# Order of the query tiles in the differential attention: alternating ascending and descending from head to head

A Trainium2 kernel in raw Bass, reviewed for correctness before it was run.

## The reference

~~~python
import math
import jax, jax.numpy as jnp
from jax import lax
import numpy as np
D_MODEL = 1024
BATCH = 1
SEQ = 1024
DEPTH = 2
DEC_BATCH = 8
DEC_SEQ = 1
PAST_LEN = 256
PAGE_SIZE = 128
N_A_LAYERS = DEPTH // 2
N_B_LAYERS = DEPTH - N_A_LAYERS
GROUP_SIZE = 16
N_GROUPS = D_MODEL // GROUP_SIZE
STATE_DIM = 64
N_HEADS = 8
HEAD_DIM = D_MODEL // N_HEADS // 2
ROT_DIM = HEAD_DIM // 4
ROPE_THETA = 500000.0
D_FF = ((8 * D_MODEL // 3 + 255) // 256) * 256
Q_BLOCK = 128
EPS = 1e-5
NEG = -1e30
kernel_name = "yoco_s5_diffattn_step"
def rmsnorm(x, g):
    xf = x.astype(jnp.float32)
    r = lax.rsqrt(jnp.mean(xf * xf, axis=-1, keepdims=True) + EPS)
    return (xf * r * g.astype(jnp.float32)).astype(x.dtype)
def rope_partial(x, pos):
    inv = ROPE_THETA ** (-jnp.arange(0, ROT_DIM, 2, dtype=jnp.float32) / ROT_DIM)
    ang = pos.astype(jnp.float32)[:, None] * inv[None, :]
    cos = jnp.cos(ang)[None, :, None, None, :]
    sin = jnp.sin(ang)[None, :, None, None, :]
    xf = x.astype(jnp.float32)
    half = ROT_DIM // 2
    x1, x2, xp = xf[..., :half], xf[..., half:ROT_DIM], xf[..., ROT_DIM:]
    out = jnp.concatenate([x1 * cos - x2 * sin, x2 * cos + x1 * sin, xp], axis=-1)
    return out.astype(x.dtype)
def swiglu(h, wg, wu, wd):
    return (jax.nn.silu(h @ wg) * (h @ wu)) @ wd
def s5_mixer(u, h0_re, h0_im, a_re, a_im, log_dt, b_re, b_im, c_re, c_im, d, w_ga, w_gb):
    bsz, seqlen, _ = u.shape
    f32 = jnp.float32
    a_re = a_re.astype(f32); a_im = a_im.astype(f32)
    dt = jnp.exp(log_dt.astype(f32))[:, None]
    mag = jnp.exp(dt * a_re)
    ang = dt * a_im
    abar_re = mag * jnp.cos(ang)
    abar_im = mag * jnp.sin(ang)
    den = a_re * a_re + a_im * a_im
    nr = abar_re - 1.0
    ni = abar_im
    f_re = (nr * a_re + ni * a_im) / den
    f_im = (ni * a_re - nr * a_im) / den
    b_re = b_re.astype(f32); b_im = b_im.astype(f32)
    bbar_re = f_re[..., None] * b_re - f_im[..., None] * b_im
    bbar_im = f_re[..., None] * b_im + f_im[..., None] * b_re
    ug = u.astype(f32).reshape(bsz, seqlen, N_GROUPS, GROUP_SIZE)
    bu_re = jnp.einsum("blgh,gph->blgp", ug, bbar_re)
    bu_im = jnp.einsum("blgh,gph->blgp", ug, bbar_im)
    ar = jnp.broadcast_to(abar_re, bu_re.shape)
    ai = jnp.broadcast_to(abar_im, bu_re.shape)
    def combine(e1, e2):
        ar1, ai1, br1, bi1 = e1
        ar2, ai2, br2, bi2 = e2
        return (ar2 * ar1 - ai2 * ai1,
                ar2 * ai1 + ai2 * ar1,
                ar2 * br1 - ai2 * bi1 + br2,
                ar2 * bi1 + ai2 * br1 + bi2)
    acum_re, acum_im, hs_re, hs_im = lax.associative_scan(combine, (ar, ai, bu_re, bu_im), axis=1)
    h0r = h0_re.astype(f32)[:, None]
    h0i = h0_im.astype(f32)[:, None]
    h_re = hs_re + acum_re * h0r - acum_im * h0i
    h_im = hs_im + acum_re * h0i + acum_im * h0r
    y = (jnp.einsum("blgp,ghp->blgh", h_re, c_re.astype(f32))
         - jnp.einsum("blgp,ghp->blgh", h_im, c_im.astype(f32)))
    y = y.reshape(bsz, seqlen, D_MODEL) + d.astype(f32) * u.astype(f32)
    z = jax.nn.gelu(y).astype(u.dtype)
    out = (z @ w_ga) * jax.nn.sigmoid(z @ w_gb)
    return out, h_re[:, -1].astype(h0_re.dtype), h_im[:, -1].astype(h0_im.dtype)
def diff_attention(q, k, v, q_pos, k_pos, lam):
    s = jnp.einsum("bqhcd,bkhcd->bhcqk", q, k, preferred_element_type=jnp.float32) * (HEAD_DIM ** -0.5)
    mask = k_pos[None, :] <= q_pos[:, None]
    s = jnp.where(mask, s, NEG)
    p = jax.nn.softmax(s, axis=-1)
    w = p[:, :, 0] - lam * p[:, :, 1]
    return jnp.einsum("bhqk,bkhe->bqhe", w.astype(v.dtype), v)
def trunk(x, pos, h0_re, h0_im, attend, p):
    bsz, seqlen, _ = x.shape
    new_re, new_im = [], []
    k = v = None
    for layer in range(DEPTH):
        h = rmsnorm(x, p["mix_norm"][layer])
        if layer < N_A_LAYERS:
            i = layer
            y, hr, hi = s5_mixer(h, h0_re[i], h0_im[i], p["ssm_a_re"][i], p["ssm_a_im"][i],
                                 p["ssm_log_dt"][i], p["ssm_b_re"][i], p["ssm_b_im"][i],
                                 p["ssm_c_re"][i], p["ssm_c_im"][i], p["ssm_d"][i],
                                 p["glu_w_a"][i], p["glu_w_b"][i])
            new_re.append(hr)
            new_im.append(hi)
        else:
            j = layer - N_A_LAYERS
            if k is None:
                kv_in = rmsnorm(x, p["kv_norm"])
                k = rope_partial((kv_in @ p["w_k"]).reshape(bsz, seqlen, N_HEADS, 2, HEAD_DIM), pos)
                v = (kv_in @ p["w_v"]).reshape(bsz, seqlen, N_HEADS, 2 * HEAD_DIM)
            q = rope_partial((h @ p["w_q"][j]).reshape(bsz, seqlen, N_HEADS, 2, HEAD_DIM), pos)
            lam_init = 0.8 - 0.6 * math.exp(-0.3 * layer)
            lam = (jnp.exp(jnp.sum(p["lambda_q1"][j].astype(jnp.float32) * p["lambda_k1"][j].astype(jnp.float32)))
                   - jnp.exp(jnp.sum(p["lambda_q2"][j].astype(jnp.float32) * p["lambda_k2"][j].astype(jnp.float32)))
                   + lam_init)
            o = attend(q, k, v, pos, lam)
            o = rmsnorm(o, p["subln"][j]) * (1.0 - lam_init)
            y = o.reshape(bsz, seqlen, D_MODEL) @ p["w_o"][j]
        x = x + y
        x = x + swiglu(rmsnorm(x, p["ffn_norm"][layer]), p["ffn_w_gate"][layer],
                       p["ffn_w_up"][layer], p["ffn_w_down"][layer])
    return rmsnorm(x, p["final_norm"]), k, v, jnp.stack(new_re), jnp.stack(new_im)
def setup_inputs(seed: int = 0) -> dict:
    key = jax.random.key(seed)
    ks = jax.random.split(key, 40)
    nrm = jax.random.normal
    n_pages = PAST_LEN // PAGE_SIZE
    n_used = DEC_BATCH * n_pages
    n_phys = n_used + max(1, n_used // 4)
    hd2 = N_HEADS * 2 * HEAD_DIM
    inp = {}
    inp["x_prompt"] = nrm(ks[0], (BATCH, SEQ, D_MODEL), jnp.float32)
    inp["x_sample"] = nrm(ks[1], (DEC_BATCH, DEC_SEQ, D_MODEL), jnp.float32)
    inp["cache_k"] = nrm(ks[2], (n_phys, PAGE_SIZE, N_HEADS, 2, HEAD_DIM), jnp.float32)
    inp["cache_v"] = nrm(ks[3], (n_phys, PAGE_SIZE, N_HEADS, 2 * HEAD_DIM), jnp.float32)
    inp["state_ssm_re"] = 0.1 * nrm(ks[4], (N_A_LAYERS, DEC_BATCH, N_GROUPS, STATE_DIM), jnp.float32)
    inp["state_ssm_im"] = 0.1 * nrm(ks[5], (N_A_LAYERS, DEC_BATCH, N_GROUPS, STATE_DIM), jnp.float32)
    inp["page_table"] = jax.random.permutation(ks[6], n_phys)[:n_used].reshape(DEC_BATCH, n_pages).astype(jnp.int32)
    inp["mix_norm"] = 1.0 + 0.01 * nrm(ks[7], (DEPTH, D_MODEL), jnp.float32)
    inp["ffn_norm"] = 1.0 + 0.01 * nrm(ks[8], (DEPTH, D_MODEL), jnp.float32)
    inp["kv_norm"] = 1.0 + 0.01 * nrm(ks[9], (D_MODEL,), jnp.float32)
    inp["final_norm"] = 1.0 + 0.01 * nrm(ks[10], (D_MODEL,), jnp.float32)
    inp["ssm_a_re"] = -0.5 + 0.01 * nrm(ks[11], (N_A_LAYERS, N_GROUPS, STATE_DIM), jnp.float32)
    inp["ssm_a_im"] = (math.pi * jnp.arange(STATE_DIM, dtype=jnp.float32)[None, None, :]
                       + 0.01 * nrm(ks[12], (N_A_LAYERS, N_GROUPS, STATE_DIM), jnp.float32))
    inp["ssm_log_dt"] = jax.random.uniform(ks[13], (N_A_LAYERS, N_GROUPS), jnp.float32,
                                           math.log(0.001), math.log(0.1))
    inp["ssm_b_re"] = nrm(ks[14], (N_A_LAYERS, N_GROUPS, STATE_DIM, GROUP_SIZE), jnp.float32) * (2 * GROUP_SIZE) ** -0.5
    inp["ssm_b_im"] = nrm(ks[15], (N_A_LAYERS, N_GROUPS, STATE_DIM, GROUP_SIZE), jnp.float32) * (2 * GROUP_SIZE) ** -0.5
    inp["ssm_c_re"] = nrm(ks[16], (N_A_LAYERS, N_GROUPS, GROUP_SIZE, STATE_DIM), jnp.float32) * STATE_DIM ** -0.5
    inp["ssm_c_im"] = nrm(ks[17], (N_A_LAYERS, N_GROUPS, GROUP_SIZE, STATE_DIM), jnp.float32) * STATE_DIM ** -0.5
    inp["ssm_d"] = nrm(ks[18], (N_A_LAYERS, D_MODEL), jnp.float32)
    inp["glu_w_a"] = nrm(ks[19], (N_A_LAYERS, D_MODEL, D_MODEL), jnp.float32) * D_MODEL ** -0.5
    inp["glu_w_b"] = nrm(ks[20], (N_A_LAYERS, D_MODEL, D_MODEL), jnp.float32) * D_MODEL ** -0.5
    inp["w_q"] = nrm(ks[21], (N_B_LAYERS, D_MODEL, hd2), jnp.float32) * D_MODEL ** -0.5
    inp["w_k"] = nrm(ks[22], (D_MODEL, hd2), jnp.float32) * D_MODEL ** -0.5
    inp["w_v"] = nrm(ks[23], (D_MODEL, hd2), jnp.float32) * D_MODEL ** -0.5
    inp["lambda_q1"] = 0.1 * nrm(ks[24], (N_B_LAYERS, HEAD_DIM), jnp.float32)
    inp["lambda_k1"] = 0.1 * nrm(ks[25], (N_B_LAYERS, HEAD_DIM), jnp.float32)
    inp["lambda_q2"] = 0.1 * nrm(ks[26], (N_B_LAYERS, HEAD_DIM), jnp.float32)
    inp["lambda_k2"] = 0.1 * nrm(ks[27], (N_B_LAYERS, HEAD_DIM), jnp.float32)
    inp["subln"] = 1.0 + 0.01 * nrm(ks[28], (N_B_LAYERS, 2 * HEAD_DIM), jnp.float32)
    inp["w_o"] = nrm(ks[29], (N_B_LAYERS, hd2, D_MODEL), jnp.float32) * hd2 ** -0.5
    inp["ffn_w_gate"] = nrm(ks[30], (DEPTH, D_MODEL, D_FF), jnp.float32) * D_MODEL ** -0.5
    inp["ffn_w_up"] = nrm(ks[31], (DEPTH, D_MODEL, D_FF), jnp.float32) * D_MODEL ** -0.5
    inp["ffn_w_down"] = nrm(ks[32], (DEPTH, D_FF, D_MODEL), jnp.float32) * D_FF ** -0.5
    return inp
def reference(x_prompt, x_sample, cache_k, cache_v, state_ssm_re, state_ssm_im, page_table,
              mix_norm, ffn_norm, kv_norm, final_norm,
              ssm_a_re, ssm_a_im, ssm_log_dt, ssm_b_re, ssm_b_im, ssm_c_re, ssm_c_im, ssm_d,
              glu_w_a, glu_w_b, w_q, w_k, w_v, lambda_q1, lambda_k1, lambda_q2, lambda_k2,
              subln, w_o, ffn_w_gate, ffn_w_up, ffn_w_down):
    p = dict(mix_norm=mix_norm, ffn_norm=ffn_norm, kv_norm=kv_norm, final_norm=final_norm,
             ssm_a_re=ssm_a_re, ssm_a_im=ssm_a_im, ssm_log_dt=ssm_log_dt,
             ssm_b_re=ssm_b_re, ssm_b_im=ssm_b_im, ssm_c_re=ssm_c_re, ssm_c_im=ssm_c_im, ssm_d=ssm_d,
             glu_w_a=glu_w_a, glu_w_b=glu_w_b, w_q=w_q, w_k=w_k, w_v=w_v,
             lambda_q1=lambda_q1, lambda_k1=lambda_k1, lambda_q2=lambda_q2, lambda_k2=lambda_k2,
             subln=subln, w_o=w_o, ffn_w_gate=ffn_w_gate, ffn_w_up=ffn_w_up, ffn_w_down=ffn_w_down)
    def attend_prompt(q, k, v, pos, lam):
        bsz, seqlen = q.shape[0], q.shape[1]
        nb = seqlen // Q_BLOCK
        qb = jnp.moveaxis(q.reshape(bsz, nb, Q_BLOCK, N_HEADS, 2, HEAD_DIM), 1, 0)
        pb = pos.reshape(nb, Q_BLOCK)
        ob = lax.map(lambda a: diff_attention(a[0], k, v, a[1], pos, lam), (qb, pb))
        return jnp.moveaxis(ob, 0, 1).reshape(bsz, seqlen, N_HEADS, 2 * HEAD_DIM)
    pos_p = jnp.arange(SEQ, dtype=jnp.int32)
    h0_p = jnp.zeros((N_A_LAYERS, x_prompt.shape[0], N_GROUPS, STATE_DIM), state_ssm_re.dtype)
    y_prompt, k_prompt, v_prompt, ssm_re_prompt, ssm_im_prompt = trunk(
        x_prompt, pos_p, h0_p, h0_p, attend_prompt, p)
    dec_b = x_sample.shape[0]
    n_pages = page_table.shape[1]
    past_len = n_pages * PAGE_SIZE
    past_k = cache_k[page_table].reshape(dec_b, past_len, N_HEADS, 2, HEAD_DIM)
    past_v = cache_v[page_table].reshape(dec_b, past_len, N_HEADS, 2 * HEAD_DIM)
    def attend_sample(q, k, v, pos, lam):
        k_all = jnp.concatenate([past_k.astype(k.dtype), k], axis=1)
        v_all = jnp.concatenate([past_v.astype(v.dtype), v], axis=1)
        k_pos = jnp.arange(past_len + q.shape[1], dtype=jnp.int32)
        return diff_attention(q, k_all, v_all, pos, k_pos, lam)
    pos_s = PAST_LEN + jnp.arange(DEC_SEQ, dtype=jnp.int32)
    y_sample, k_sample, v_sample, ssm_re_sample, ssm_im_sample = trunk(
        x_sample, pos_s, state_ssm_re, state_ssm_im, attend_sample, p)
    return (y_prompt, y_sample, k_prompt, v_prompt, ssm_re_prompt, ssm_im_prompt,
            k_sample, v_sample, ssm_re_sample, ssm_im_sample)
_drawn_inputs = setup_inputs
def setup_inputs(seed=0):
    import zlib
    import numpy as np
    out = dict(_drawn_inputs(seed))
    spreads = {}
    factors = {'mix_norm': 5.482,
     'ffn_norm': 5.882,
     'kv_norm': 21.031,
     'final_norm': 33.244,
     'ssm_a_re': 16.05,
     'lambda_q1': 5.705,
     'lambda_k1': 8.0,
     'subln': 64.0,
     'lambda_k2': 2.887}
    for name, (base, spread) in spreads.items():
        noise = np.random.default_rng([zlib.crc32(name.encode()), seed]).standard_normal(out[name].shape)
        drawn = base * np.exp(spread * noise) if base else spread * noise
        out[name] = __import__('jax').numpy.asarray(drawn.astype(out[name].dtype))
    for name, factor in factors.items():
        out[name] = (out[name] * factor).astype(out[name].dtype)
    return out
~~~

## The kernel before

This version passed the check below.

Parts that the change does not touch are left out, as marked.

~~~python
import math
from contextlib import ExitStack
import numpy as np
import concourse.bass as bass
from concourse import mybir
F32 = mybir.dt.float32
F32R = mybir.dt.float32r
BF16 = mybir.dt.bfloat16
I32 = mybir.dt.int32
ALU = mybir.AluOpType
ACT = mybir.ActivationFunctionType
AXX = mybir.AxisListType.X
AXY = mybir.AxisListType.XY
ds = bass.ds
P = 128
DM = 1024
KT = DM // P
SEQ = 1024
NS = 8
T = SEQ + NS
NC = 3
CW = T // NC
TB = CW // 4
DFF = 2816
FT = DFF // P
NIT = FT // 2
NH = 8
HC = 16
HD = 64
ROT = 16
EPS = 1e-5
PAGE = 128
NPG = 2
NG = 64
ST = 64
L = 8
NB = SEQ // L
PAIRS = NG // 2
PARTS = 4
PP = PAIRS // PARTS
GP = NG // PARTS
KQ = KT // PARTS
NW = 9
NJ, NI = 16, 8
NN = NW + NJ + NI
BW = NS + NB
HW_ = NS + 1 + NB
UW = 2 * NS + NB
XCH = 8
LAM_INIT = 0.8 - 0.6 * math.exp(-0.3)
TWO_PI = 2.0 * math.pi
MAGIC = 12582912.0
# ... lines 53 to 56 left out
SIN_SCALE = 6.283185
PI_SCALE = 3.1415925
HALF_PI = 1.57079625
ZN = 32
N_UNITS = 2 * KT + 2 * (3 * FT) + 3 * KT + KT
SEG1 = 108
U_GLU, U_FFN0 = 0, 2 * KT
U_KVQ = U_FFN0 + 3 * FT
U_O = U_KVQ + 3 * KT
U_FFN1 = U_O + KT
GL0, DN0, OP0 = 3, 8, 6
FIRST = [(t, n) for n in range(NC) for t in range(2)]
HK = KT // 2
HW2 = HK * P
U_DOWN = (U_FFN0 + 2 * FT, U_FFN1 + 2 * FT)
STEPS = ("P1", "P5", "P6", "G1", "V1", "P2", "P7", "G2", "V2", "P4", "P3")
STEPS1 = ("P1", "P5", "G1", "V1", "P6", "P2", "P7", "G2", "V2", "P4", "P3")
STEPS0 = ("P1", "P5", "P2", "P6", "G1", "V1", "P7", "G2", "V2", "P4", "P3")
SLOTS = ("S1", "S2", "A11", "A21", "S3", "A12", "A22", "S4")
FREED = {"S1": "P5", "S2": "P6", "A11": "G1", "A21": "V1", "S3": "P7", "A12": "G2", "A22": "P4", "S4": "P3"}
NSTEP = len(STEPS)
SKIP_USED, SKIP_HI = 2 * FT - 1, 2 * FT
AT_QT, AT_SC, AT_W, AT_OT, AT_CP = range(1, 6)
# ... lines 80 to 85 left out
def build(nc, d):
    ctx = ExitStack()
    with ctx:
# ... lines 89 to 100 left out
        def sem(name):
            return ctx.enter_context(nc.semaphore(name))
        X_AT = top[0]
        X = place("X", [P, KT, T], F32)
        RAW_AT = top[0]
# ... lines 106 to 127 left out
        STMP_AT = top[0]
# ... lines 129 to 138 left out
        ACT_AT = top[0]
        act_hi = place("act_hi", [P, KT, T], F32R)
        act_lo = place("act_lo", [P, KT, T], F32R)
        HID_AT = top[0]
        hid_hi = place("hid_hi", [P, 2, 2, T], F32R)
        hid_lo = place("hid_lo", [P, 2, 2, T], F32R)
        MISC_AT = top[0]
        END = nc.sbuf_usable_end
# ... lines 147 to 149 left out
        R = place("R", [P, T], F32, misc)
# ... lines 151 to 158 left out
        Z = nc.alloc_sbuf_tensor_at("Z", [P, KT, T], F32, offset=HID_AT)
        Y = nc.alloc_sbuf_tensor_at("Y", [P, KT, T], F32, offset=ACT_AT)
# ... lines 161 to 166 left out
        BPAD_AT = rx[0]
        b_in = place("b_in", [P, 2, PAIRS, 16], F32, rx)
        bpad = nc.alloc_sbuf_tensor_at("bpad", [P, 2, 2, PP, 2, 16], F32, offset=BPAD_AT)
        HI_AT, LO_AT = RAW_AT + 16384, RAW_AT + 2 * 16384
# ... lines 171 to 173 left out
        LOW_AT = ACT_AT + KT * T * 4
# ... lines 175 to 188 left out
        H = place("H", [P, 2, PP, HW_], F32, rx)
# ... lines 190 to 193 left out
        RT = place("RT", [P, PP, 2, P], F32, rb)
# ... lines 195 to 215 left out
        E = place("E", [P, 2, PP, NB], F32, ra)
# ... lines 217 to 241 left out
        O = nc.alloc_sbuf_tensor_at("O", [P, NH, KT, P], F32, offset=HID_AT)
# ... lines 243 to 262 left out
        pair = [ctx.enter_context(nc.psum_tensor(f"pair{i}", [P, 1024], F32)) for i in range(4)]
# ... lines 264 to 306 left out
        a_vt, a_v, a_s, a_max, a_exp, a_mix = (sem(x) for x in ("a_vt", "a_v", "a_s", "a_max", "a_exp", "a_mix"))
        a_rho, a_tr, a_wt, a_o, a_oc, a_sq, a_rd = (sem(x) for x in ("a_rho", "a_tr", "a_wt", "a_o", "a_oc", "a_sq", "a_rd"))
        on_sum, on_std, on_tr, on_hi, on_lo = (sem(x) for x in ("on_sum", "on_std", "on_tr", "on_hi", "on_lo"))
        d_smp, d_qrow, d_qout = (sem(x) for x in ("d_smp", "d_qrow", "d_qout"))
# ... lines 311 to 318 left out
        passed = sem("passed")
        y_done, y_out = sem("y_done"), sem("y_out")
        y_scaled, y_last = sem("y_scaled"), sem("y_last")
        y_rows = d["y_t"].rearrange("(k p) t -> p k t", p=P)
        block = ctx.enter_context(nc.Block())
        n_const = [0, 0]
        slots = [(tt % 4, tt in (0, 1, KT, KT + 1)) for tt in range(3 * KT)]
        n_out = [16 * sum(1 for s, r in slots if s == x and not r) for x in range(4)]
        n_qk = [16 * sum(1 for s, r in slots[:2 * KT] if s == x and not r) for x in range(4)]
        def bc(ap, axis, shape):
            return ap.unsqueeze(axis).to_broadcast(shape)
        def by_bank(ap, w):
            return ap.rearrange("p (g b s) -> p g b s", g=2, s=64)[:, :, 0:w // 64]
        def by_key(ap):
            return ap.rearrange("p (b g s) -> p g b s", g=2, s=64)
        def by_step(ap):
            return ap.rearrange("p (i s b) -> p s i b", s=L, b=P // L)
        def by_place(ap):
            return ap.rearrange("p (s i b) -> p s i b", s=L, b=P // L)
        def cs(n):
            return slice(n * CW, (n + 1) * CW)
        def settle(eng):
            eng.sem_inc(passed, 1)
        class Chain:
            def __init__(self, eng, own, base=0, settle=False):
                self.eng, self.own, self.base, self.n, self.settle = eng, own, base, 0, settle
            def add(self, ins):
                self.n += 1
                ins.then_inc(self.own, 1)
            def sync(self):
                self.eng.wait_ge(self.own, self.base + self.n)
                if self.settle:
                    settle(self.eng)
            def step(self, ins):
                self.add(ins)
                self.sync()
        def has_values(v):
            return v % KT in (2, 3, 4, 5) and v // KT + 1 < NH
        HALF = SEQ // 2
        def quadrants(f, b):
            u = (U_FFN0, U_FFN1)[f] + 2 * b
            a1, a2 = w_raw[:, u % 4, :], w_raw[:, (u + 1) % 4, :]
            return {"A11": a1[:, 0:HW2], "A12": a1[:, HW2:], "A21": a2[:, 0:HW2], "A22": a2[:, HW2:]}
        def slot_of(f, name):
            at = SLOTS.index(name)
            r, c = (U_DOWN[f] + at // 2) % 4, at % 2 * HW2
            return w_hi[:, r, c:c + HW2], w_lo[:, r, c:c + HW2]
        def wait_slot(eng, f, b, name):
            if b:
                eng.wait_ge(st_step, past(FT * f + b - 1, FREED[name]))
            else:
                at, u0 = SLOTS.index(name), (U_FFN0, U_FFN1)[f]
                eng.wait_ge(w_used, u0 - 4 + at // 2 + 2 - f * SKIP_USED)
        def wait_units(eng, f, b):
            u = (U_FFN0, U_FFN1)[f] + 2 * b
            for x in (u, u + 1):
                eng.wait_ge(w_in[x % 4], x // 4 * 16 + 16)
        T_HI = {2: (0, 1, 2, 3), 3: (10, 11, 12, 13), 4: (22, 23, 8, 9)}
        T_LO = {2: (4, 5, 6, 7), 3: (14, 15, 16, 17), 4: (18, 19, 20, 21)}
        def t_raw(x, k):
            return mixed_f[:, T_LO[x][k], :]
        def t_one(k):
            return mixed_f[:, T_HI[4][k], :]
        first_tile = sq[:].rearrange("p n t -> p (n t)")
        def hid_loads(f, i):
            return 16 * (f * (NIT + 1) // 2 + i // 2 + 1 + i % 2)
        def attention_steps(eng, step):
            for v in range(NH * KT):
                step(v, v // KT, KT - 1 - v % KT)
        def store_part(eng, q):
            eng.dma_start(d["z"][q].rearrange("s h g b -> (s h) g b"), zblk[:, :, NS:BW]).then_inc(z_out, 16)
            eng.dma_start(d["zn"][q], zblk[0:16, :, 0:NS]).then_inc(z_out, 16)
        def load_part(eng, q):
            for k in range(KQ):
                eng.dma_start(Z[:, KQ * q + k, 0:SEQ].rearrange("p (s b) -> p s b", s=L),
                              d["z"][q].rearrange("s (k h) g b -> k (h g) s b", k=KQ)[k]).then_inc(z_in[q], 16)
            eng.dma_start(Z[:, KQ * q:KQ * q + KQ, SEQ:T], d["zn"][q].rearrange("(k h) g b -> (h g) k b", k=KQ)
                          ).then_inc(z_in[q], 16)
        ACT_BLOCKS = (L - 3, L - 1)
        def load_blocks(eng, q, n):
            for g2 in range(2):
                eng.dma_start(TMs[q % 2][16 * n:16 * n + 16, :, g2, (L - 1 - n) * 16:P],
                              Kc[16 * g2:16 * g2 + 16, :, 0:(n + 1) * 16]).then_inc(t_in, 16)
        @block.sync
        def _(sp):
            def const(dst, src, late=1):
                n_const[late] += 16
                sp.dma_start(dst, src).then_inc(const_in if late else const0_in, 16)
            const(a_in[:], d["s_abc"], 0)
            const(nvec[:], d["c_nvec"], 0)
            for dst, src in ((b_in, "s_b"), (gb, "s_gb"), (c_in, "s_c")):
                sp.dma_start(dst[:], d[src]).then_inc(b_loaded, 16)
            for j in range(XCH):
                g0 = (j % 2) * (GP // 2)
                sp.dma_start(ublk[j // 2][:, g0:g0 + GP // 2, :], d["x_b"][:, j * (GP // 2):(j + 1) * (GP // 2), :]
                             ).then_inc(xb_in[j], 16)
                if j == 0:
                    sp.dma_start(blk1[:], d["c_blk"]).then_inc(blk_in, 16)
                    const(ident[:], d["c_ident"])
                    const(negid[:], d["c_negid"])
                    const(d32[:], d["s_d"])
                    const(delta[:], d["c_delta"])
                    const(h0[:], d["s_h0"])
            const(ones[:], d["c_ones"])
            const(gains[:], d["gains"])
# ... lines 424 to 699 left out
        def _(act):
# ... lines 701 to 713 left out
            def rows_of_chunks(v):
                for n in range(NC):
                    act.wait_ge(nm_bc, 3 * v + n + 1)
                    a.activation(R[:, cs(n)], bank[5 + n][:, 0:CW], ACT.Copy).then_inc(nm_r, 1)
            def row(v, n):
                act.wait_ge(nm_bc, 3 * v + n + 1)
                a.activation(R[:, cs(n)], bank[6][:, 0:CW], ACT.Copy).then_inc(nm_r, 1)
            def high(w, g, first, last):
                for i in range(first, last):
                    n, k = i // KT, i % KT
                    a.activation(act_hi[:, k, cs(n)], X[:, k, cs(n)], ACT.Copy, scale=gains[:, g, k:k + 1]).then_inc(at_hi, 1)
            def slot_high(f, b, name):
                wait_slot(act, f, b, name)
                n4, hi = 4 * (FT * f + b), slot_of(f, name)[0]
                if name in ("A11", "A21", "A12", "A22"):
                    wait_units(act, f, b)
                    a.activation(hi, quadrants(f, b)[name], ACT.Copy).then_inc(st_hi_a, 1)
                else:
                    n = int(name[1])
                    act.wait_ge(st_sum, n4 + n)
                    src = stmp[:] if n <= 2 else quadrants(f, b)["A11" if n == 3 else "A12"]
                    a.activation(hi, src, ACT.Copy).then_inc(st_hi_s, 1)
            def mixed_high(f, x, ks, w=None):
                for k in ks:
                    act.wait_ge(cb_raw, 16 * f + {2: (5, 6, 11, 12), 3: (9, 10, 15, 16), 4: (7, 8, 13, 14)}[x][k])
                    if x == 4:
                        act.wait_ge(at_lo, 24 * w + 8 + k + 1)
                    a.activation(mixed[:, T_HI[x][k], :], t_raw(x, k), ACT.Copy).then_inc(cb_hi, 1)
            def first_product(B):
                act.wait_ge(st_step, past(B, "P1"))
                if B:
                    act.wait_ge(st_ev, 8 * B - 1)
                a.activation(tmp[:, 3, :], bank[5 * (B % FT) % 8][:, 0:CW], ACT.Copy).then_inc(st_p1, 1)
            def silu(B, n):
                x = gates[B % 2][:, n, :]
# ... lines 749 to 756 left out
            def norm_into_blocks(f, v, w, g, before, chunk):
                before(0)
                for k in range(HK):
                    a.activation(t_raw(3, k), X[:, k, cs(1)], ACT.Copy, scale=gains[:, g, k:k + 1]).then_inc(cb_copy, 1)
                before(1)
                before(2)
# ... lines 763 to 771 left out
                for k in range(HK):
                    act.wait_ge(cb_raw, 16 * f + k + 1)
                    a.activation(act_hi[:, k, cs(1)], t_one(k), ACT.Copy).then_inc(at_hi, 1)
                slot_high(f, 0, "A12")
                mixed_high(f, 2, (2, 3))
# ... lines 777 to 809 left out
            def first_high(f, t):
                act.wait_ge(hid_in[1 - t], hid_loads(f, 1 - t) - 16 * (1 - t))
                act.wait_ge(st_step, past(FT * f + FT - 1, "P6"))
                a.activation(hid_hi[:, 0, t, :], first_tile if t == 0 else hid_raw[0][:, 1, :], ACT.Copy).then_inc(hid_hi_s, 1)
            def hidden_high(f, i):
                act.wait_ge(hid_in[i % 2], hid_loads(f, i))
# ... lines 816 to 819 left out
                for t in range(2):
                    a.activation(hid_hi[:, i % 2, t, :], hid_raw[i % 2][:, t, :], ACT.Copy).then_inc(hid_hi_s, 1)
            def ffn(f):
                for b in range(FT):
# ... lines 824 to 843 left out
            def table(q, step):
                CB, SB = CBs[q % 2], SBs[q % 2]
# ... lines 846 to 865 left out
            def padded(q):
# ... lines 867 to 871 left out
                for g2 in range(2):
                    rows = slice(64 * g2, 64 * g2 + 64)
                    last = a.activation(bpad[rows, q % 2, :, :, g2, :], bbar[rows, :, q * PP:q * PP + PP, :], ACT.Copy)
                last.then_inc(s5_bp, 1)
            def turned(q):
                if q:
                    act.wait_ge(s5_vs, q)
                for r in range(4):
                    act.wait_ge(s5_t, 4 * q + r + 1)
                    a.activation(RT[:, 2 * r:2 * r + 2, :, :].rearrange("p a c n -> p (a c n)"),
                                 bank[4 + r], ACT.Copy).then_inc(s5_rt, 1)
            def initial(q):
                if q == 0:
# ... lines 885 to 887 left out
                a.activation(H[:, :, :, 0:NS],
                             h0[:, :, q * PP:q * PP + PP, :], ACT.Copy).then_inc(s5_h0, 1)
            def samples(q):
                act.wait_ge(s5_vs, q + 1)
                a.activation(hs[:, :, q * PP:q * PP + PP, :],
                             bank[7][:, 0:2 * PP * NS].rearrange("p (x a b) -> p x a b", x=2, b=NS), ACT.Copy
                             ).then_inc(s5_vsc, 1)
            def kernel_copy(q):
                if q:
                    act.wait_ge(t_in, 256 * q)
                for r in range(2):
                    act.wait_ge(s5_k, 2 * q + r + 1)
                    a.activation(Kc[:, 4 * r:4 * r + 4, :].rearrange("p a n -> p (a n)"), bank[4 + r][0:32, :], ACT.Copy
                                 ).then_inc(s5_kc, 1)
            def kernel_rows(q):
# ... lines 903 to 929 left out
            def z_high(k):
                act.wait_ge(z_in[k // 2], 48)
                a.activation(by_step(act_hi[:, k, 0:SEQ]), by_place(Z[:, k, 0:SEQ]), ACT.Copy).then_inc(z_hi, 1)
            def z_samples(q):
                act.wait_ge(z_in[q], 48)
                ks = slice(KQ * q, KQ * q + KQ)
                a.activation(act_hi[:, ks, SEQ:T], Z[:, ks, SEQ:T], ACT.Copy).then_inc(zs_hi, 1)
            def weight_high(u):
                act.wait_ge(w_in[u], 16)
                act.wait_ge(s5_t, 4 * PARTS)
                a.activation(w_hi[:, u, :], w_raw[:, u, :], ACT.Copy).then_inc(w_hi_done, 1)
            for q in range(PARTS):
                if q + 1 < PARTS:
# ... lines 943 to 989 left out
            def norm_at_end():
                for q in range(24):
# ... lines 992 to 997 left out
                    if q >= 16:
                        k = q - 16
                        a.activation(X[:, k, cs(2)], X[:, k, cs(2)], ACT.Copy, scale=gains[:, 5, k:k + 1]
                                     ).then_inc(y_scaled, 1)
                root(4, 2)
# ... lines 1003 to 1026 left out
            act.wait_ge(s5_small, 5)
            a.activation(lamt[:, 2:4], lamt[:, 0:2], ACT.Exp).then_inc(smp_act, 1)
            def rows_of(x):
                return x.rearrange("a m j t -> m a j t")
            for tt in range(3 * KT - 2):
                if tt == KT - 2:
                    for n in range(NC):
                        act.wait_ge(kv_ready, 3 * KT // 2 - 3 + n + 1)
                        high(2, 4, n * KT, n * KT + KT)
                slot, rot = slots[tt]
                which, m = (rows_of(d["qt"]), rows_of(d["kt"]), d["vt"])[tt // KT], tt % KT
                if not rot:
                    act.wait_ge(kv_evicted, max(6 * (tt // 2) + 6, 12))
                    act.dma_start(which[m], stage[:, slot, :]).then_inc(kv_out[slot], 16)
                if m == 2 and tt // KT != 2:
                    act.wait_ge(kv_roped, 1 + tt // KT)
                    for x in range(2):
                        act.dma_start(which[x], roped[:, x, :]).then_inc(rope_out, 16)
                if tt == KT + 2:
                    act.wait_ge(smp_pe, AT_QT)
                    a.activation(qrow[:].rearrange("b c m j -> b m c j"),
                                 pair[3][0:NS, :].rearrange("b (m c j) -> b m c j", m=8, c=HC), ACT.Copy
                                 ).then_inc(d_qrow, 1)
                    act.wait_ge(d_qrow, 1)
                    act.dma_start(d["qrow"], qrow[:].rearrange("b c m j -> b (c m j)")).then_inc(d_qout, 16)
            def last_values():
                for tt in (3 * KT - 2, 3 * KT - 1):
                    act.wait_ge(kv_evicted, 9 * KT)
                    act.dma_start(d["vt"][tt % KT], stage[:, slots[tt][0], :]).then_inc(kv_out[slots[tt][0]], 16)
            def v_rows():
                act.wait_ge(a_vt, 1)
                a.activation(vtok[:, 0].rearrange("p b e -> p (b e)"), pair[2][:], ACT.Copy).then_inc(a_v, 1)
            def evict(v):
                act.wait_ge(a_tr, v + 1)
                if v >= 2:
                    act.wait_ge(a_o, v - 1)
                n = (KT - v % KT) * P
                a.activation(wT[:, v % 2, 0:n], pair[2][:, 0:n], ACT.Copy).then_inc(a_wt, 1)
            def out(v):
                act.wait_ge(a_o, v + 1)
                if v == 0:
                    for x in range(4):
                        act.wait_ge(kv_out[x], n_out[x])
                if has_values(v):
                    j, par = 2 * (v % KT) - 4, (v // KT + 1) % 2
                    a.activation(vtok[:, par, j:j + 2, :], bank[6 + v % 2][:, P:3 * P].rearrange("p (b e) -> p b e", b=2),
                                 ACT.Copy).then_inc(a_v, 1)
                a.activation(O[:, v // KT, KT - 1 - v % KT, :], bank[6 + v % 2][:, 0:P], ACT.Copy).then_inc(a_oc, 1)
            def out_squares(h):
                act.wait_ge(a_oc, KT * h + KT)
                if h:
                    act.wait_ge(a_rd, h)
                a.activation(osq[:], O[:, h], ACT.Square).then_inc(a_sq, 1)
            def step(v, h, i):
                w = (i + 1) * 64
                at = KT * h + i
                for x in range(2):
                    act.wait_ge(a_max, v * 2 + (x + 1))
                    if v >= 2:
                        act.wait_ge(a_mix, v - 1)
                    if v == 0 and x == 0:
                        act.wait_ge(kv_ready, 3 * (3 * KT // 2))
                    a.activation(by_key(prob[:, v % 2, x, 0:2 * w]), by_bank(pair[x][:], w), ACT.Exp, bias=nmx[:, v % 2, x:x + 1],
                                 accum_out=sums[:, x, at:at + 1]).then_inc(a_exp, 1)
                if v == 0:
                    last_values()
                    v_rows()
                if v >= 2:
                    evict(v - 2)
                if v >= 3:
                    out(v - 3)
                if h and v % KT == 2:
                    out_squares(h - 1)
                if v == 53:
                    rms(0, 48, 1)
                    act.wait_ge(smp_dve, AT_SSQ)
                    a.activation(oS2[:], oS2[:], ACT.Sqrt, scale=1.0 / P, bias=eps_t[:]).then_inc(smp_act, 1)
                if v == 6:
                    act.wait_ge(smp_dve, AT_S2)
                    a.activation(p2[:], bank[5][:, 0:2 * P + 1], ACT.Exp, bias=dsc[:, 0:1], accum_out=dsc[:, 1:2]
                                 ).then_inc(smp_act, 1)
                if v == 7:
                    act.wait_ge(smp_pe, AT_W)
                    a.activation(wtok[:].rearrange("p a b -> p (a b)"), bank[5][:, 0:192], ACT.Copy).then_inc(smp_act, 1)
            def rms(first, last, summed):
                act.wait_ge(on_sum, summed)
# ... lines 1113 to 1118 left out
            act.wait_ge(smp_dve, AT_FIN)
            a.activation(act_hi[:, :, SEQ:T].rearrange("p h b -> p b h"), oS[:], ACT.Copy).then_inc(smp_act, 1)
            def head_high(h):
                for x in range(2):
                    act.wait_ge(on_tr, 2 * h + x + 1)
                    a.activation(act_hi[:, h, x * HALF:(x + 1) * HALF], bank[6 + x], ACT.Copy, scale=gsub[:]).then_inc(on_hi, 1)
            head_high(0)
            out_squares(NH - 1)
# ... lines 1127 to 1143 left out
        def _(dve):
# ... lines 1145 to 1258 left out
            def block(f, b, late=None, last=None):
# ... lines 1260 to 1263 left out
                G, U = gates[B % 2], tmp
# ... lines 1265 to 1460 left out
            def sines(q):
                SB = SBs[q % 2]
# ... lines 1463 to 1488 left out
            def states(q):
                pr = slice(q * PP, q * PP + PP)
                CB, SB = CBs[q % 2], SBs[q % 2]
# ... lines 1492 to 1597 left out
                z_low(k)
            z_samples(3)
            def glu(m, n):
                dve.wait_ge(gl_sig, m * 3 + (n + 1))
                tt(tmp[:, n, :], bank[2 * n][:, 0:CW], gate[:, n, :], ALU.mult).then_inc(gl_mul, 1)
                dve.wait_ge(gl_mul, m * 3 + (n + 1))
                x = X[:, ds(m, 1), cs(n)].rearrange("p o t -> p (o t)")
                tt(x, x, tmp[:, n, :], ALU.add).then_inc(gl_done, 1)
                dve.wait_ge(nm_add, m * 3 + (24 + n - 2))
                add_square(1, m * 3 + n, n)
            clear_sums(1)
            c.step(v_.tensor_scalar(ngain[:], gains[:, 2:4, :], -1.0, None, ALU.mult))
            for n in range(NC):
                dve.wait_ge(x_in[n], 16)
            with dve.Fori(0, KT - 2) as m:
                for n in range(NC):
                    glu(m, n)
            def down(f, i):
                for q in range(24):
                    dve.wait_ge(dn_ready, 264 * f + 24 * i + q + 1)
                    x = X[:, q % 8, cs(q // 8)]
                    tt(x, x, bank[(6 + q) % 8][:, 0:CW], ALU.add).then_inc(dn_added, 1)
                    if i == 0 and q == 11:
                        hidden_low(f, 1)
            def ffn(f):
                for b in range(1, FT):
                    block(f, b)
                for i in range(NIT - 1 - f):
                    down(f, i)
                    if i + 2 < NIT:
                        hidden_low(f, i + 2)
            norm_into_blocks(0, 1, 0, 2, lambda n: glu(KT - 2, n), lambda n: glu(KT - 1, n))
            ffn(0)
            norm_behind_down(0, 2, 1, 1)
            def row_max(v, x):
                dve.wait_ge(a_s, v * 2 + (x + 1))
                w = (KT - v % KT) * 64
                v_.tensor_reduce(nmx[:, v % 2, x:x + 1], pair[x].rearrange("p (g n) -> p g n", g=2)[:, :, 0:w], axis=AXY, op=ALU.max,
                                 negate=True).then_inc(a_max, 1)
            seen = [0, 0, 0, 0]
            KEY_STEPS = range(19, 19 + 2 * NS, 2)
            for kvq_tile in range(3 * KT):
                p = kvq_tile // 2
                if kvq_tile % 2 == 0 and p >= 2:
                    dve.wait_ge(d_smp, kvq_tile - 2)
                    for x in range(2):
                        dve.wait_ge(kv_out[slots[kvq_tile + x][0]], seen[slots[kvq_tile + x][0]])
                    for n in range(NC):
                        if kvq_tile == 3 * KT - 2 and n == NC - 1:
                            row_max(0, 0)
                            row_max(0, 1)
                        dve.wait_ge(kv_ready, 3 * p + n + 1)
                        evict(n, 2 * n, slots[kvq_tile][0], HD ** -0.5 if kvq_tile < KT else 1.0)
                        if kvq_tile == KT - 2:
                            low(2, 4, n * KT, n * KT + KT)
                        if 3 * p + n in KEY_STEPS:
                            key_products(KEY_STEPS.index(3 * p + n))
                dve.wait_ge(kv_evicted, max(6 * p + 6, 12))
                m, keep = kvq_tile % KT, (qS, kS, vS)[kvq_tile // KT]
                slot = slots[kvq_tile][0]
                if not slots[kvq_tile][1]:
                    seen[slot] += 16
                if slots[kvq_tile][1]:
                    if m == 0:
                        continue
                    x1, x2 = stage[:, slots[kvq_tile - 1][0], :], stage[:, slot, :]
                    dve.wait_ge(rope_in, 32)
                    dve.wait_ge(rope_out, 32 * (kvq_tile // KT))
                    c.add(tt(roped[:, 0, :], x1, cosr[:], ALU.mult))
                    c.step(tt(rtmp[:], x2, sinr[:], ALU.mult))
                    c.step(tt(roped[:, 0, :], roped[:, 0, :], rtmp[:], ALU.subtract))
                    c.add(tt(roped[:, 1, :], x2, cosr[:], ALU.mult))
                    c.step(tt(rtmp[:], x1, sinr[:], ALU.mult))
# ... lines 1671 to 1757 left out
            DECODE = {5: sample_max, 6: sample_probs, 8: lambda: sample_weights(0), 9: lambda: sample_weights(1),
# ... lines 1759 to 1801 left out
        def _(pe):
# ... lines 1803 to 2009 left out
            def block(f, b, w, beside):
                B = FT * f + b
# ... lines 2012 to 2147 left out
                        down_tile(bank[q % 6][:, 0:CW], u, i, q)
                for b in range(FT):
                    block(f, b, w, {} if b else first_chunks)
                for i in range(NIT - 1 - f):
                    down(i)
                if f:
                    down_two(U_DOWN[f] + 2 * (NIT - 2), NIT - 2)
                else:
                    down_last(U_DOWN[f] + 2 * (NIT - 1), NIT - 1)
            ffn(0, 0, first_chunks, 2)
            def projections(x, w, beside={}):
                pe.wait_ge(w_split, U_KVQ + x + 2)
                for n in range(NC):
                    if w:
                        pe.wait_ge(at_lo, 24 * w + 8 * n + 8)
                    pe.wait_ge(kv_evicted, 3 * (x - 2) + 2 * n + 2)
                    pair_of_units(n, U_KVQ + x, kv_ready, beside)
            pe.wait_ge(dn_added, DN0 + 264)
            first_pairs(U_KVQ, 1, kv_evicted, lambda s: 2 * s + 2, kv_ready,
                        {(1, 0): lambda: sums(2, 0, 8), (1, 1): lambda: spread(2, 0), (2, 1): lambda: sums(2, 1, 16),
                         (3, 1): lambda: spread(2, 1), (4, 1): lambda: sums(2, 2, 24), (5, 0): lambda: spread(2, 2)})
            for x in range(4, 3 * KT - 2, 2):
                projections(x, 2 if x == KT else 0)
                if x == KT:
                    pe.wait_ge(d_smp, KT)
                    for m in range(KT):
                        last = t_.transpose(pair[3][0:NS, m * P:(m + 1) * P], qS[:, m, :], ident[:])
                    last.then_inc(smp_pe, 1)
            def values():
                pe.wait_ge(hd_in[0], 144)
                for kb in range(KT):
                    last = t_.transpose(pair[2][:, kb * P:(kb + 1) * P], vT[:, 0, kb * P:(kb + 1) * P], ident[:])
                    if kb == 0:
                        last.then_inc(w_used, 1)
                last.then_inc(a_vt, 1)
            def scores(v, x):
                h, i = v // KT, KT - 1 - v % KT
                par = h % 2
                if v % KT == 0:
                    pe.wait_ge(hd_in[par], 144 * (h // 2 + 1))
                if v:
                    pe.wait_ge(a_exp, v * 2 + (x - 1))
                w = (i + 1) * 64
                for g in range(2):
                    rows = slice(64 * g, 64 * g + 64)
                    mm(bank[2 * x + g][:, 0:w], (qd[par] if h else qd_first)[rows, x, i * P:(i + 1) * P], kh[rows, par, x, 0:w], True, False)
                for g in range(2):
                    rows = slice(64 * g, 64 * g + 64)
                    last = mm(bank[2 * x + g][:, w - 64:w], identb[rows, :], maskb[rows, :], False, True)
                last.then_inc(a_s, 1)
            def outputs(v):
                h, i = v // KT, KT - 1 - v % KT
                if v == 0:
                    pe.wait_ge(d_qrow, 1)
                pe.wait_ge(a_wt, v + 1)
                pe.wait_ge(a_v, 4 * h + 1)
                if v >= 2:
                    pe.wait_ge(a_oc, v - 1)
                for kb in range(i + 1):
                    last = mm(bank[6 + v % 2][:, 0:P], wT[:, v % 2, kb * P:(kb + 1) * P],
                              vtok[:, h % 2, kb, :], kb == 0, kb == i)
                if has_values(v):
                    pe.wait_ge(hd_in[(h + 1) % 2], 144 * ((h + 1) // 2 + 1))
                    for j in range(2):
                        kb = 2 * (v % KT) - 4 + j
                        last = t_.transpose(bank[6 + v % 2][:, (j + 1) * P:(j + 2) * P], vT[:, (h + 1) % 2, kb * P:(kb + 1) * P],
                                            ident[:])
                last.then_inc(a_o, 1)
            def turn(v):
                pe.wait_ge(a_mix, v + 1)
                if v == 8:
                    pe.wait_ge(smp_act, AT_WC)
                if v in (16, 24, 32, 40):
                    pe.wait_ge(d_row, v // 2 - 4)
                if v == 48:
                    pe.wait_ge(smp_dve, AT_SSQ)
                if v:
                    pe.wait_ge(a_wt, v)
                else:
                    pe.wait_ge(a_v, 1)
                for kb in range(KT - v % KT):
                    last = t_.transpose(pair[2][:, kb * P:(kb + 1) * P], wmix[:, v % 2, kb * P:(kb + 1) * P],
                                        ident[:])
                last.then_inc(a_tr, 1)
            def step(v, h, i):
                if v + 1 < NH * KT:
                    scores(v + 1, 0)
                    scores(v + 1, 1)
                if v >= 1:
                    turn(v - 1)
                if v == 5:
                    sample_scores()
                if v % KT in (5, 6) and 1 <= h <= 4:
                    sample_values(2 * h - 2 + v % KT - 5)
                if v == 45:
                    sample_turn()
                if v == 46:
                    sample_sums()
                if v >= 2:
                    outputs(v - 2)
                if v == 7:
                    sample_mix()
            def sample_scores():
                pe.wait_ge(d_red, 2 * NS + 1)
                pe.wait_ge(smp_dve, AT_NEW)
                for j in range(NPG):
                    t_.transpose(bank[5][:, j * P:(j + 1) * P], stok[:, j, :], ident[:])
                mm(bank[5][:, 2 * P:2 * P + 1], newl[:].rearrange("p b c -> p (b c)"), ones[:, 0:1], True, True
                   ).then_inc(smp_pe, 1)
            def sample_mix():
                pe.wait_ge(smp_dve, AT_P2N)
                for j in range(NPG):
                    mm(bank[5][:, j * 64:(j + 1) * 64], p2[:, j * P:(j + 1) * P], pairsel[:], True, True)
                mm(bank[5][:, 128:192], wnew[:], pairsel[:], True, True).then_inc(smp_pe, 1)
            def sample_values(b):
                pe.wait_ge(d_wp, 2)
                for j in range(NPG):
# ... lines 2265 to 2290 left out
            def head_half(h, x):
# ... lines 2292 to 2294 left out
                else:
                    pe.wait_ge(a_oc, NH * KT)
                for i in range(4):
                    last = t_.transpose(bank[6 + x][:, i * P:(i + 1) * P], O[:, h, 4 * x + i, :], ident[:])
# ... lines 2299 to 2344 left out
def constants():
# ... lines 2346 to 2365 left out
    return {
        "c_nvec": np.tile(nvec, (P, 1)),
# ... lines 2368 to 2371 left out
        "c_delta": np.tile(np.eye(16, dtype=f), (2, 1)),
# ... lines 2373 to 2377 left out
        "c_eye8": np.tile(np.eye(NS, dtype=f).reshape(1, 64), (P, 1)),
# ... lines 2379 to 2396 left out
def kernel(x_prompt, x_sample, cache_k, cache_v, state_ssm_re, state_ssm_im, page_table,
# ... lines 2398 to 2446 left out
    for name, a in arrays.items():
        feed[name] = np.ascontiguousarray(a)
        d[name] = nc.dram_tensor(name, a.shape, mybir.dt.from_np(a.dtype), kind="ExternalInput").ap()
    for name, shape in outs.items():
        d[name] = nc.dram_tensor(name, shape, F32, kind="ExternalOutput").ap()
    for name, shape in scratch.items():
        d[name] = nc.dram_tensor(name, shape, F32, kind="Internal").ap()
# ... lines 2454 to 2468 left out
~~~

## The change

The attention loop used to walk the eight causal query tiles of every head from the widest to the narrowest. A new helper `tile_of(v)` makes even heads walk upwards and odd heads downwards, so neighbouring heads meet at tiles of equal width and the pipelined engines see a smoother load. Every width, score slice, transpose count, eviction size and output index is now derived from `tile_of(v)`. The step numbering and all semaphore counts stay as they were.

~~~diff
--- before.py
+++ after.py
@@ -351,8 +351,10 @@
                     settle(self.eng)
             def step(self, ins):
                 self.add(ins)
                 self.sync()
+        def tile_of(v):
+            return v % KT if v // KT % 2 == 0 else KT - 1 - v % KT
         def has_values(v):
             return v % KT in (2, 3, 4, 5) and v // KT + 1 < NH
         HALF = SEQ // 2
         def quadrants(f, b):
@@ -383,9 +385,9 @@
         def hid_loads(f, i):
             return 16 * (f * (NIT + 1) // 2 + i // 2 + 1 + i % 2)
         def attention_steps(eng, step):
             for v in range(NH * KT):
-                step(v, v // KT, KT - 1 - v % KT)
+                step(v, v // KT, tile_of(v))
         def store_part(eng, q):
             eng.dma_start(d["z"][q].rearrange("s h g b -> (s h) g b"), zblk[:, :, NS:BW]).then_inc(z_out, 16)
             eng.dma_start(d["zn"][q], zblk[0:16, :, 0:NS]).then_inc(z_out, 16)
         def load_part(eng, q):
@@ -1059,9 +1061,9 @@
             def evict(v):
                 act.wait_ge(a_tr, v + 1)
                 if v >= 2:
                     act.wait_ge(a_o, v - 1)
-                n = (KT - v % KT) * P
+                n = (tile_of(v) + 1) * P
                 a.activation(wT[:, v % 2, 0:n], pair[2][:, 0:n], ACT.Copy).then_inc(a_wt, 1)
             def out(v):
                 act.wait_ge(a_o, v + 1)
                 if v == 0:
@@ -1070,9 +1072,9 @@
                 if has_values(v):
                     j, par = 2 * (v % KT) - 4, (v // KT + 1) % 2
                     a.activation(vtok[:, par, j:j + 2, :], bank[6 + v % 2][:, P:3 * P].rearrange("p (b e) -> p b e", b=2),
                                  ACT.Copy).then_inc(a_v, 1)
-                a.activation(O[:, v // KT, KT - 1 - v % KT, :], bank[6 + v % 2][:, 0:P], ACT.Copy).then_inc(a_oc, 1)
+                a.activation(O[:, v // KT, tile_of(v), :], bank[6 + v % 2][:, 0:P], ACT.Copy).then_inc(a_oc, 1)
             def out_squares(h):
                 act.wait_ge(a_oc, KT * h + KT)
                 if h:
                     act.wait_ge(a_rd, h)
@@ -1630,9 +1632,9 @@
             ffn(0)
             norm_behind_down(0, 2, 1, 1)
             def row_max(v, x):
                 dve.wait_ge(a_s, v * 2 + (x + 1))
-                w = (KT - v % KT) * 64
+                w = (tile_of(v) + 1) * 64
                 v_.tensor_reduce(nmx[:, v % 2, x:x + 1], pair[x].rearrange("p (g n) -> p g n", g=2)[:, :, 0:w], axis=AXY, op=ALU.max,
                                  negate=True).then_inc(a_max, 1)
             seen = [0, 0, 0, 0]
             KEY_STEPS = range(19, 19 + 2 * NS, 2)
@@ -2180,9 +2182,9 @@
                     if kb == 0:
                         last.then_inc(w_used, 1)
                 last.then_inc(a_vt, 1)
             def scores(v, x):
-                h, i = v // KT, KT - 1 - v % KT
+                h, i = v // KT, tile_of(v)
                 par = h % 2
                 if v % KT == 0:
                     pe.wait_ge(hd_in[par], 144 * (h // 2 + 1))
                 if v:
@@ -2195,9 +2197,9 @@
                     rows = slice(64 * g, 64 * g + 64)
                     last = mm(bank[2 * x + g][:, w - 64:w], identb[rows, :], maskb[rows, :], False, True)
                 last.then_inc(a_s, 1)
             def outputs(v):
-                h, i = v // KT, KT - 1 - v % KT
+                h, i = v // KT, tile_of(v)
                 if v == 0:
                     pe.wait_ge(d_qrow, 1)
                 pe.wait_ge(a_wt, v + 1)
                 pe.wait_ge(a_v, 4 * h + 1)
@@ -2224,9 +2226,9 @@
                 if v:
                     pe.wait_ge(a_wt, v)
                 else:
                     pe.wait_ge(a_v, 1)
-                for kb in range(KT - v % KT):
+                for kb in range(tile_of(v) + 1):
                     last = t_.transpose(pair[2][:, kb * P:(kb + 1) * P], wmix[:, v % 2, kb * P:(kb + 1) * P],
                                         ident[:])
                 last.then_inc(a_tr, 1)
             def step(v, h, i):
~~~

## The check

The check is the build for the chip, then a run in the instruction-level simulator with its race detector on. The run must end, and the outputs must be finite and agree with the reference within bounds. The ways it can end:

A. it passes
B. a data race: two accesses to the same memory (SBUF, PSUM or DRAM) that nothing orders, a PSUM bank conflict among them
C. a semaphore race: a wait that different increments can meet, or an increment or clear that is not ordered with a wait and can change what the wait sees
D. deadlock or hang: instructions wait on each other for ever, whether the build finds the cycle, the simulator stops, or the run times out
E. NaN or inf turns up in an output or on the way
F. wrong values: finite, but they differ from the reference by more than the check allows
G. a read of memory that was never written or still holds another tile's data, or an access out of bounds
H. the build refuses the kernel: no space, an operand or instruction that the hardware rules do not allow, or a check of the builder such as low-precision accumulation
I. the chip stops the program with an error

## The review, before the run

The step count stays at 64; only the tile width belonging to each step moves. Counts come first, then everything that depended silently on which steps are narrow.

**Consistency of the index.** `row_max`, `scores`, `evict`, `out`, `outputs`, `turn` and `attention_steps` all use `tile_of`. For a given v, the widths written to `pair[x]`, reduced, exponentiated, transposed and evicted agree. The DVE mixing body is not shown, but it receives `i` through `attention_steps`. For i=0, w=64 and the mask matmul covers columns 0:64, which the `True` matmul has just written. Safe.

**Semaphores.** `a_s`, `a_max`, `a_exp`, `a_mix`, `a_tr`, `a_wt`, `a_o` and `a_oc` are incremented once per v or per (v, x), independent of width. No wait is starved and no new cycle appears.

**Score banks 0–3.** `scores(v, x)` waits `a_exp >= 2v + x - 1`, which is the exp of v-1 on the same x. Safe.

**Values.** `outputs` waits `a_v >= 4h+1`, so all eight value blocks are present before any tile of the head. Safe for either order.

**O and its squares.** `out_squares(h)` waits for all eight tiles of the head. The first write still waits on `kv_out`. Safe as far as shown.

**Banks 6 and 7.** `outputs` uses columns 0:P and the value transposes use P:3P, still chosen by v. Safe.

**pair[2], which is banks 4 and 5.** This deserves the least trust. `turn(v)` writes blocks 0..i into `pair[2]`; blocks 4 and up lie in bank 5. The decode work borrows bank 5 at fixed steps: `sample_scores` at PE step 5, the `p2` exp at ACT step 6, `sample_mix` at PE step 7 and the `wtok` copy at ACT step 7.

In the old order, steps 4 to 7 had i = 3, 2, 1, 0. Those transposes stayed inside bank 4, so bank 5 was free until `turn(8)`, which is guarded by `pe.wait_ge(smp_act, AT_WC)`. In the new order head 0 ascends, so steps 4 to 7 have i = 4, 5, 6, 7 and all of them use bank 5.

- PE step 5: `turn(4)` writes block 4 to bank 5 columns 0:128. `sample_scores` then transposes into bank 5 columns 0:256. Its only waits are `d_red` and `smp_dve >= AT_NEW`. `evict(4)` reads `pair[2][:, 0:640]` only at ACT step 6, so the attention weights can be overwritten before they are copied.
- PE step 6: `turn(5)` writes blocks 4 and 5, bank 5 columns 0:256. Its waits are `a_mix >= 6` and `a_wt >= 5`. The latter is met by `evict(4)`, which ACT issues before the `p2` activation reading `bank[5][:, 0:2 * P + 1]`. Nothing makes `turn(5)` wait for `p2`, and `p2` waits only on `AT_S2`, not on `a_tr >= 6`. PE writes and ACT reads the same bytes of one bank without order.
- PE step 7: `turn(6)` writes bank 5 columns 0:384, and `sample_mix` overwrites columns 0:192 before `evict(6)` at ACT step 8.

The `turn(5)`/`p2` pair stays unordered however DVE orders `sample_max` against the next `row_max`. The Trainium skill's PSUM page says that a TensorE write and a ScalarE access to one bank and quadrant must be kept apart by a semaphore.

`sample_values` runs at `v % KT in (5, 6)` of heads 1 to 4, and the `d_row` guards sit at `turn` 16, 24, 32 and 40. This points to the same borrowing, now exposed in ascending heads 2 and 4.

The values would also be wrong, but the race detector should object first. No unwritten read or illegal operand was found.

Chances: A 3%, B 88%, C 1%, D 2%, E 1%, F 4%, G 1%, H 0%, I 0%.

Forecast: B

## The result

The version failed with a data race.

~~~text
PsumBankConflict: PSUM bank conflict (core 0): Activation READ(pair2) and the earlier PE WRITE(pair2) both use PSUM bank 5, partitions 0-31, and nothing orders them: the earlier instruction is PE instruction #8364 and engine Activation is only synchronized with PE instructions through #8361. Two engines may not access one 2048-byte PSUM bank within the same 32-partition quadrant at the same time, reads included and whether or not their bytes overlap (here partitions 0-127 on PE and 0-127 on Activation): the bank is one single-ported RAM per partition and the hardware does not arbitrate. On trn2 the NEFF runs to completion and NRT reports TRAINIUM_NC_ERROR_TYPE_PSUM_COLLISION (NRT_EXEC_COMPLETED_WITH_ERR, code 1004), a colliding read can return corrupted data and a colliding Activation or DVE write is mostly dropped; measured for every pairing of a PE write, an Activation read or write and a DVE read or write in one block, clean across quadrants and across banks. Order the two with a semaphore wait, or put them on different banks. (neuron-cc's scheduler fences such pairs, in a pass concourse does not run; Tile serializes the accesses to each PSUM bank.)
Prior Instruction I-20419 :  PE Matmult out=[dt.float32@pair2_set+768:[[1024, 128], [1, 1]]] in=[dt.float32@ones_56_set:[[128, 128], [1, 1]], dt.float32@newl_174_set:[[128, 128], [1, 128]]] start_tensor_calc=True stop_tensor_calc=True tile_size=(128, 128) tile_position=(0, 0)  update:S[smp_pe]++1
Current Instruction I-4098 : ACT Activation wait:S[a_o]>=3 out=[dt.float32@wT_162_set:[[2048, 128], [1, 640]]] in=[dt.float32@pair2_set:[[1024, 128], [1, 640]], 0, 1, 0] func=ActivationFunctionType.Copy  update:S[a_wt]++1
~~~

## The repair

A later version passed the same check. Against the failing version:

~~~diff
--- before.py
+++ after.py
@@ -347,19 +347,19 @@
                 ins.then_inc(self.own, 1)
             def sync(self):
                 self.eng.wait_ge(self.own, self.base + self.n)
                 if self.settle:
                     settle(self.eng)
             def step(self, ins):
                 self.add(ins)
                 self.sync()
         def tile_of(v):
-            return v % KT if v // KT % 2 == 0 else KT - 1 - v % KT
+            return (4, 7, 6, 5, 3, 2, 1, 0)[v % KT]
         def has_values(v):
             return v % KT in (2, 3, 4, 5) and v // KT + 1 < NH
         HALF = SEQ // 2
         def quadrants(f, b):
             u = (U_FFN0, U_FFN1)[f] + 2 * b
             a1, a2 = w_raw[:, u % 4, :], w_raw[:, (u + 1) % 4, :]
             return {"A11": a1[:, 0:HW2], "A12": a1[:, HW2:], "A21": a2[:, 0:HW2], "A22": a2[:, HW2:]}
         def slot_of(f, name):
             at = SLOTS.index(name)
~~~

## Why

The fault is a clash over PSUM bank 5. `pair[2]` is `[P, 1024]` in F32, so it fills two banks of 512 columns. Its blocks 0 to 3 lie in bank 4, and blocks 4 to 7 lie in bank 5.

The attention steps use `pair[2]` for transposed weights. The decode work borrows `bank[5]` at fixed step numbers. `if v == 5: sample_scores()` on PE writes columns 0:256 with two transposes and column 256 with one matmul.

In the old order, steps 4 to 7 of every head had tiles 3, 2, 1, 0, which never reach bank 5. The new line `return v % KT if v // KT % 2 == 0 else KT - 1 - v % KT` makes even heads ascend. Steps 4 to 7 of head 0 then have tiles 4, 5, 6, 7, and all of them reach bank 5.

The message counts out exactly:

- The ACT instruction waits `S[a_o]>=3`. `evict(v)` waits `a_o >= v - 1`, so v is 4. It reads 640 columns, which is `(tile_of(4) + 1) * P` = 5 × 128. Its last 128 columns are in bank 5.
- The PE instruction writes `pair2_set+768`, from `ones` and `newl`, and updates `smp_pe`. Column 768 is 512 + 256, which is `bank[5][:, 2 * P:2 * P + 1]`, the last matmul of `sample_scores`.
- In PE step 5, `turn(4)` comes before `sample_scores()`. `evict(4)`, in ACT step 6, waits `a_tr >= 5`, which the last transpose of `turn(4)` raises. That covers PE work up to that transpose and nothing after it. The gap from #8361 to #8364 fits the two transposes and one matmul of `sample_scores`, although the tool's numbering is not printed.

In the other direction, the printed waits of `sample_scores` are on `d_red` and `smp_dve`. The earlier wait in `turn(4)`, `a_wt >= 4`, covers the evictions up to `evict(3)` and not `evict(4)`. So PE writes bank 5 while ACT may be reading it. The first of the two transposes before the reported matmul also writes over columns 0:128 of bank 5, where block 4 of `turn(4)` lies.

The repair is one line: `return (4, 7, 6, 5, 3, 2, 1, 0)[v % KT]`. Every head now takes its four wide tiles in steps 0 to 3 and tiles 3, 2, 1, 0 in steps 4 to 7. `evict(4)` then reads 512 columns, bank 4 only.

The handover into the borrowed window uses existing waits. `evict(3)`, the last attention read of bank 5 before the borrowed steps, raises `a_wt` to 4. `turn(4)` waits for that value and precedes `sample_scores` in PE order. The next attention transposes into bank 5 are in `turn(8)`, behind `pe.wait_ge(smp_act, AT_WC)`.

This cures the clash, because the two users no longer hold the bank at the same steps. It adds no semaphore, and it gives up the alternation between heads. The edits that replaced `KT - v % KT` and `KT - 1 - v % KT` by `tile_of` remain in the passing version and are not at fault.

The evidence does not settle whether heads 2 and 4 would also have failed, since the run stopped at the first conflict. The steps (5, 6) of `sample_values` and the `d_row` guards at 16, 24, 32 and 40 suggest similar borrowing, but most of that body is left out. The clash of `turn(5)` with the `p2` activation was not reached either.

## On a chip

Yes. The Trainium skill's PSUM page says that a TensorE write overlapping a ScalarE read of one bank and quadrant raises `PSUM_COLLISION`, with status 1004, and can return wrong data. By the code, the transposes of `sample_scores` can also overwrite block 4 before `evict(4)` copies it, which gives wrong attention weights even without an overlap in time; this depends on timing and was not run.

## The review in hindsight

The forecast of B was right, and the place named as least trusted, `pair[2]`, is the place that failed. The deciding step was laying tile numbers against step numbers: the old steps 4 to 7 "stayed inside bank 4", while the new ones "have i = 4, 5, 6, 7 and all of them use bank 5".

The review's first bullet, `sample_scores` against `evict(4)` with `pair[2][:, 0:640]`, names the two steps the tool reported. The reported PE instruction is the matmul into column 256, which the bullet does not mention.

That bullet speaks of overwritten weights, and the review rests its race claim on `turn(5)` and `p2`, one PE step later. The caution was sound: the DVE body is left out, and if `sample_max` waited for `sample_scores` and came before the next `row_max`, the wait on `a_max` in ACT step 6 could have ordered `evict(4)` after `sample_scores`. The message shows that nothing ordered the first pair: ACT was synchronized with PE only through #8361, which fits `evict(4)` waiting `a_tr >= 5`. The bank-conflict rule applied there without the later pair.

## What to carry to other kernels

When a change reorders the trips of a loop, list everything else keyed to a fixed trip number, and check what each such trip now touches. A buffer lent out at certain steps may be safe only because the trips there are narrow, with no semaphore saying so. For PSUM, compare by bank rather than by column: the reported write and read shared no bytes and still conflicted. A wait on a producer's semaphore orders none of the producer's work after that increment, so look at what the same engine issues next on that bank.
